# Reordered hand schedule of the prologue, with four combined-weight differences moved from VectorE to a ScalarE negation plus an accumulating DMA

A Trainium2 kernel in Tile, reviewed for correctness before it was run.

## The reference

~~~python
import numpy as np
def setup_inputs():
    B, S, D, K = 8, 4096, 512, 8
    return {
        "x": np.random.randn(B, S, D).astype(np.float32),
        "kernel": np.random.randn(K, D, D).astype(np.float32),
    }
def reference(x, kernel):
    B, S, D = x.shape
    K = kernel.shape[0]
    out = np.zeros_like(x)
    for k in range(K):
        if k == 0:
            shifted = x
        else:
            shifted = np.concatenate([np.zeros((B, k, D), dtype=np.float32), x[:, :-k, :]], axis=1)
        out += np.matmul(shifted, kernel[k])
    return out.astype(np.float32)
import numpy as _np_drawn
_drawn = setup_inputs
def setup_inputs():
    _np_drawn.random.seed(254267279)
    return _drawn()
~~~

## The kernel before

This version passed the check below.

~~~python
from contextlib import ExitStack
import concourse.bass as bass
import concourse.tile as tile
from concourse import bass_utils, mybir
from concourse._compat import with_exitstack
from concourse.masks import make_identity
LO, HI, MID = 0, 1, 2
H1, H0, MI, PL = 0, 1, 2, 3
LEAF = ()
@with_exitstack
def kernel_body(
    ctx: ExitStack,
    tc: tile.TileContext,
    x: bass.AP,
    kernel: bass.AP,
    out: bass.AP,
):
    nc = tc.nc
    B, S, D = x.shape
    K = kernel.shape[0]
    P = 128
    DC = D // P
    RUN = B * S // P
    G = S // RUN
    HEAD, STEP, R = K // 2, 12, 20
    NB = (RUN - HEAD) // STEP
    assert K == 8 and D == 512 and S % RUN == 0 and RUN == HEAD + NB * STEP
    bf = mybir.dt.bfloat16
    f32 = mybir.dt.float32
    ADD = mybir.AluOpType.add
    SUB = mybir.AluOpType.subtract
    MUL = mybir.AluOpType.mult
    PSUM = bass.MemoryType.PSUM
    xr = x.rearrange("b (g t) d -> (b g) t d", t=RUN)
    orr = out.rearrange("b (g t) d -> (b g) t d", t=RUN)
    kr = kernel.rearrange("k (c p) d -> p c k d", p=P)
    wpool = ctx.enter_context(tc.tile_pool(name="w", bufs=1))
    spool = ctx.enter_context(tc.tile_pool(name="s", bufs=1))
    ypool = ctx.enter_context(tc.tile_pool(name="y", bufs=5))
    dpool = ctx.enter_context(tc.tile_pool(name="xd", bufs=RUN // 4 - 3, space=bass.MemoryType.DRAM))
    ppool = ctx.enter_context(tc.tile_pool(name="p", bufs=1, space=PSUM))
    ctx.enter_context(tc.manual_schedule())
    W = {}
    for a in (H1, H0, MI):
        for b_ in (LO, HI, MID):
            for c_ in (LO, HI, MID):
                if a != H0 or b_ == MID or c_ != MID:
                    W[a, b_, c_] = wpool.tile([P, DC, D], bf, name=f"w{a}{b_}{c_}")
    WP = wpool.tile([P, 9 * DC, D], bf, name="w3")
    for i, bc in enumerate(((MID, HI), (MID, LO), (MID, MID), (LO, MID), (HI, MID),
                            (LO, HI), (HI, HI), (LO, LO), (HI, LO))):
        W[(PL, *bc)] = WP[:, DC * i:DC * i + DC]
    XR = spool.tile([P, R, D], bf, name="XR")
    Z = spool.tile([P, 11, D], bf, name="Z")
    SX = [spool.tile([P, 5, D], bf, name=f"S{i}") for i in range(2)]
    F = spool.tile([P, 4, D], bf, name="F")
    AX = [spool.tile([P, 2, D], bf, name=f"A{i}") for i in range(2)]
    DT = spool.tile([P, D], f32, name="DT")
    ident = spool.tile([P, P], bf, name="ident")
    junk = spool.tile([P, 2], bf, name="junk")
    def wide(z):
        return z.bitcast(f32).rearrange("p (t b) d -> p t (b d)", b=2)
    H, zero = WP[:, 0:8], DT.bitcast(bf)[:, 0:D]
    xin = {0: W[MI, MID, MID], 4: W[MI, MID, HI], 8: W[MI, MID, LO]}
    def tt(o, a, b, op):
        nc.vector.tensor_tensor(out=o, in0=a, in1=b, op=op)
    def pair(k):
        return ppool.tile([P, 2, D], f32, name=f"pp{k}")
    def load(o, src):
        nc.gpsimd.dma_start(out=o, in_=src)
    def rows(o, t, n):
        load(o, xr[:, t:t + n, :])
    def transpose(t, src):
        o = place(t)
        nc.sync.dma_start_transpose(
            out=XR[:, o:o + 4, :].rearrange("p j (c m) -> p (j c) m", m=P),
            in_=src.rearrange("p j d -> p (j d)"))
    xd = {}
    def load_x(t):
        if t < RUN:
            xd[t] = dpool.tile([P, 4, D], bf, name="xd")
            rows(xd[t], t, 4)
    def behind(z):
        nc.gpsimd.tensor_copy(out=junk, in_=z[:, 0:2])
    def transpose_x(t):
        if t < RUN:
            transpose(t, xd[t])
    def place(t):
        return (t + 4) % R
    def product(bank, comp, w, start):
        for c in range(DC):
            nc.tensor.matmul(bank, lhsT=comp[:, c * P:(c + 1) * P], rhs=w[:, c, :],
                             start=start and c == 0, stop=c == DC - 1,
                             skip_group_check=True)
    class Node:
        def __init__(self, k, t, a):
            self.k, self.t, self.a = k, t, a
            self.z, self.o = Z, 4 if a in (MI, H0) else 0
            self.leaf = k in LEAF or a == H0
            self.p = {}
    def zsum(o, t0, t1, n, op):
        done = 0
        while done < n:
            p0, p1 = place(t0 + done), place(t1 + done)
            m = min(n - done, R - p0, R - p1)
            tt(Z[:, o + done:o + done + m], XR[:, p0:p0 + m], XR[:, p1:p1 + m], op)
            done += m
    def node_z(n):
        t = n.t
        if n.a == PL:
            zsum(0, t - 3, t + 1, 7, ADD)
        elif n.a == MI:
            zsum(4, t + 1, t - 3, 7, SUB)
        elif n.a == H1:
            zsum(0, t - 7, t + 1, 7, SUB)
        else:
            zsum(7, t, t + 8, 4, SUB)
    def node_A(n):
        tt(AX[n.k % 2], n.z[:, n.o + 2:n.o + 4], n.z[:, n.o + 3:n.o + 5], ADD)
    def node_s(n):
        tt(SX[n.k % 2], n.z[:, n.o:n.o + 5], n.z[:, n.o + 2:n.o + 7], ADD)
    def node_F(n, b_):
        if not n.leaf:
            s = SX[n.k % 2]
            tt(F[:, 2 * b_:2 * b_ + 2], s[:, 2 * b_:2 * b_ + 2], s[:, 2 * b_ + 1:2 * b_ + 3], ADD)
    def comps(n):
        s, a = SX[n.k % 2], AX[n.k % 2]
        return (n.z[:, n.o + 3], [a[:, 0], a[:, 1]], [s[:, j] for j in range(5)],
                [F[:, j] for j in range(4)])
    def node_a1(n):
        n.q = pair(3)
        u, a, _, _ = comps(n)
        if n.leaf:
            product(n.q[:, 1], u, W[n.a, MID, MID], True)
            nc.scalar.mul(out=n.q[:, 0], in_=n.q[:, 1], mul=-1.0)
        else:
            product(n.q[:, 1], a[1], W[n.a, MID, HI], True)
            nc.scalar.copy(out=n.q[:, 0], in_=n.q[:, 1])
    def node_a0(n):
        product(n.q[:, 0], comps(n)[1][0], W[n.a, MID, LO], False)
    def node_u(n):
        u, a, _, _ = comps(n)
        if n.leaf:
            product(n.q[:, 1], a[1], W[n.a, MID, HI], False)
        else:
            product(n.q[:, 1], u, W[n.a, MID, MID], False)
    def node_seed(n, b_):
        n.p[b_] = pair((2 * n.k + b_) % 3)
        o, q = (n.p[b_], n.q) if n.leaf else (n.p[b_][:, 1], n.q[:, 1])
        if b_ == LO:
            nc.scalar.copy(out=o, in_=q)
        else:
            nc.scalar.mul(out=o, in_=q, mul=-1.0)
    def node_dts(n):
        if not n.leaf:
            nc.scalar.copy(out=DT, in_=n.q[:, 0])
    def node_v(n, b_):
        if not n.leaf:
            product(n.p[b_][:, 1], comps(n)[2][1 + 2 * b_], W[n.a, b_, MID], False)
    def node_d(n, b_):
        if n.leaf:
            return
        p = n.p[b_]
        if b_ == LO:
            tt(p[:, 0], DT, p[:, 1], SUB)
        else:
            nc.vector.scalar_tensor_tensor(out=p[:, 0], in0=p[:, 1], scalar=-1.0,
                                           in1=DT, op0=MUL, op1=SUB)
    def node_l(n, b_, j):
        o = n.p[b_][:, j]
        if n.leaf:
            for c_ in (LO, HI):
                product(o, comps(n)[2][2 * b_ + j + c_], W[n.a, b_, c_], False)
        else:
            product(o, comps(n)[3][2 * b_ + j], W[n.a, b_, j], False)
    def store(t, y):
        nc.sync.dma_start(out=orr[:, t:t + 2, :], in_=y)
    cc, dd = {}, {}
    def y_tile():
        return ypool.tile([P, 2, D], f32, name="y")
    def node_e(n, b_):
        p, t = n.p[b_], n.t + 2 * b_
        if n.a == PL:
            cc[b_] = y_tile()
            nc.scalar.mul(out=cc[b_], in_=p, mul=0.5)
        elif n.a == MI:
            dd[b_] = y_tile()
            nc.vector.scalar_tensor_tensor(out=dd[b_], in0=p, scalar=-0.5,
                                           in1=cc[b_], op0=MUL, op1=ADD)
        elif n.a == H1:
            y = y_tile()
            tt(y, p, dd[b_], ADD)
            store(t, y)
        elif n.k == len(nodes) - 1 and b_ == HI:
            for j, eng in enumerate((nc.scalar, nc.sync)):
                tt(dd[b_][:, j], dd[b_][:, j], p[:, j], SUB)
                eng.dma_start(out=orr[:, t + 8 + j, :], in_=dd[b_][:, j])
        else:
            tt(dd[b_], dd[b_], p, SUB)
            store(t + 8, dd[b_])
    def middle(n, b_):
        nc.vector.scalar_tensor_tensor(out=cc[b_], in0=cc[b_], scalar=2.0,
                                       in1=dd[b_], op0=MUL, op1=SUB)
        store(n.t + 4 + 2 * b_, cc[b_])
    def load_w(tap):
        n = K - 1 - tap
        load(W[n >> 2, n >> 1 & 1, n & 1], kr[:, :, tap, :])
    def wsum(a, b_, c_):
        o = W[a, b_, c_]
        if a == MI and b_ != MID and c_ != MID:
            tt(o, W[H0, b_, c_], W[H1, b_, c_], SUB)
        elif b_ == c_ == MID:
            tt(o, W[a, MID, LO], W[a, MID, HI], SUB)
        elif b_ == MID:
            tt(o, W[a, HI, c_], W[a, LO, c_], SUB)
        else:
            tt(o, W[a, b_, LO], W[a, b_, HI], SUB)
    def plus(*which):
        for b_, c_ in which:
            tt(W[PL, b_, c_], W[H0, b_, c_], W[H1, b_, c_], ADD)
    bank = {}
    def fill(pw):
        for h in range(2):
            nc.tensor.matmul(pw[:, h], lhsT=zero[:, 0:P], rhs=zero, start=True, stop=True)
    def transpose_pe(name, k, src, t0, t1):
        o = pair(k).bitcast(bf).rearrange("p a (b d) -> p (a b) d", b=2)
        for t in range(t0, t1):
            for c in range(DC):
                nc.tensor.transpose(o[:, t - t0, c * P:(c + 1) * P], src[:, t, c * P:(c + 1) * P],
                                    ident)
        bank[name] = o[:, 0:t1 - t0]
    def to(z):
        return z.rearrange("p t (c m) -> p t c m", m=P)[:, :, :, 1:P]
    def prev(z):
        return z.rearrange("p t (c m) -> p t c m", m=P)[:, :, :, 0:P - 1]
    def history(eng, t, name):
        z = XR[:, place(t):place(t) + bank[name].shape[1]]
        eng(out=to(z), in_=prev(bank[name]))
        nc.vector.memset(z[:, :, 0:D:G], 0.0)
    def here(eng, t, name, a, b):
        eng(out=XR[:, place(t) + a:place(t) + b], in_=bank[name][:, a:b])
    def load_xin(t, a=0, b=4):
        rows(xin[t][:, a:b], t + a, b - a)
    XF = wide(WP[:, 8:16])
    def cast(eng, a, b):
        eng(out=xin[0][:, a:b], in_=XF[:, a:b])
    def direct(tap, t):
        n = K - 1 - tap
        product(pd[t // 2][:, t % 2], XR[:, place(t - tap)], W[n >> 2, n >> 1 & 1, n & 1], tap == 0)
    def direct_out(b_):
        y = y_tile()
        nc.scalar.copy(out=y, in_=pd[b_])
        store(2 * b_, y)
    def seed_plus(b_, c_):
        nc.scalar.copy(out=W[PL, b_, c_], in_=W[H1, b_, c_])
    def seed_minus(b_, c_):
        nc.scalar.mul(out=W[MI, b_, c_], in_=W[H1, b_, c_], mul=-1.0)
    def add_h0(a, b_, c_):
        nc.gpsimd.dma_start(out=W[a, b_, c_], in_=W[H0, b_, c_], accum_op=ADD)
    def z_rows(n, a, b):
        zsum(a, n.t - 3 + a, n.t + 1 + a, b - a, ADD)
    def s_rows(n, a, b):
        tt(SX[n.k % 2][:, a:b], Z[:, a:b], Z[:, a + 2:b + 2], ADD)
    nodes = [None] + [Node(1 + 4 * k + i, HEAD + STEP * k, a) for k in range(NB)
                      for i, a in enumerate((PL, MI, H1, H0))]
    SLOT = {
        PL: "s l00 F1 a0 l01 u l11 e0 s0 z s1 v0 F0 A x dt d0 v1 d1 l10 a1 e1",
        MI: "s l01 l00 F1 a0 u l11 e0 s0 z s1 dt A F0 v0 x v1 d1 l10 d0 e1 a1",
        H1: "s l00 F1 a0 l01 u l11 s0 dt e0 z s1 A F0 g0 v0 d0 r v1 d1 l10 e1",
        H0: "s l00 F1 b1 l01 a0 u e0 l11 s0 z s1 dt F0 A v0 x d0 g1 v1 d1 l10 a1 e1",
    }
    def step(k):
        cur = nodes[k]
        nxt = nodes[k + 1] if k + 1 < len(nodes) else None
        two = nodes[k + 2] if k + 2 < len(nodes) else None
        def moves():
            if two and two.a == H1:
                transpose_x(two.t + 12)
                transpose_x(two.t + 16)
            elif two and two.a == H0:
                transpose_x(two.t + 20)
        def rows_ahead():
            if two and two.t + 2 * STEP < RUN:
                behind(AX[cur.k % 2][:, 1])
                for t in range(two.t + 2 * STEP, two.t + 3 * STEP, 4):
                    load_x(t)
        acts = {
            "F1": (cur, lambda: node_F(cur, 1)), "F0": (nxt, lambda: node_F(nxt, 0)),
            "s": (nxt, lambda: node_s(nxt)), "z": (two, lambda: node_z(two)), "A": (two, lambda: node_A(two)),
            "l00": (cur, lambda: node_l(cur, 0, LO)), "l01": (cur, lambda: node_l(cur, 0, HI)),
            "l10": (cur, lambda: node_l(cur, 1, LO)), "l11": (cur, lambda: node_l(cur, 1, HI)),
            "a0": (nxt, lambda: node_a0(nxt)), "u": (nxt, lambda: node_u(nxt)),
            "a1": (two, lambda: node_a1(two)), "b1": (nxt, lambda: node_a1(nxt)),
            "s0": (nxt, lambda: node_seed(nxt, 0)), "s1": (nxt, lambda: node_seed(nxt, 1)),
            "dt": (nxt, lambda: node_dts(nxt)),
            "v0": (nxt, lambda: node_v(nxt, 0)), "v1": (nxt, lambda: node_v(nxt, 1)),
            "d0": (nxt, lambda: node_d(nxt, 0)), "d1": (nxt, lambda: node_d(nxt, 1)),
            "e0": (cur, lambda: node_e(cur, 0)), "e1": (cur, lambda: node_e(cur, 1)),
            "x": (cur, moves), "r": (cur, rows_ahead), "g0": (cur, lambda: middle(cur, 0)), "g1": (cur, lambda: middle(cur, 1)),
        }
        return acts
    def go(k, name):
        there, act = step(k)[name]
        if there:
            act()
    pd = {0: pair(0), 1: pair(1)}
    load_w(0)
    rows(H[:, 4:8], RUN - 4, 4)
    make_identity(nc, ident)
    nc.vector.memset(zero, 0.0)
    nc.sync.dma_start(out=XF, in_=xr[:, 0:4, :])
    cast(nc.vector.tensor_copy, 2, 4)
    for k in range(7):
        fill(pair(2 + k % 2))
    go(3, "v1")
    cast(nc.scalar.copy, 0, 2)
    transpose_pe("x0", 2, xin[0], 0, 4)
    load_w(4)
    here(nc.scalar.copy, 0, "x0", 2, 4)
    go(3, "d0")
    load_w(5)
    load_w(1)
    here(nc.scalar.copy, 0, "x0", 0, 2)
    fill(pair(3))
    load_w(7)
    fill(pair(3))
    direct(0, 3)
    direct(0, 2)
    fill(pair(2))
    transpose_pe("h4", 3, H, 4, 8)
    history(nc.scalar.copy, -4, "h4")
    load_w(3)
    plus((HI, HI))
    wsum(H1, HI, MID)
    wsum(MI, HI, HI)
    plus((HI, LO))
    wsum(MI, HI, LO)
    direct(0, 1)
    direct(0, 0)
    direct(4, 3)
    fill(pair(2))
    wsum(PL, HI, MID)
    direct(4, 0)
    direct(4, 2)
    direct(4, 1)
    wsum(H1, MID, LO)
    wsum(MI, HI, MID)
    plus((LO, LO))
    direct(5, 3)
    wsum(MI, LO, LO)
    wsum(PL, MID, LO)
    load_w(6)
    direct(1, 0)
    rows(H[:, 1:4], RUN - 7, 3)
    direct(1, 3)
    direct(5, 1)
    direct(5, 2)
    direct(1, 1)
    direct(7, 3)
    direct(1, 2)
    direct(3, 3)
    direct(3, 2)
    direct(3, 0)
    wsum(H0, MID, LO)
    load_w(2)
    load_xin(4)
    wsum(H1, LO, MID)
    wsum(H1, MID, HI)
    wsum(H1, MID, MID)
    direct(6, 2)
    direct(3, 1)
    transpose_pe("h3", 2, H, 1, 4)
    history(nc.scalar.copy, -7, "h3")
    direct(6, 3)
    load_xin(8, 0, 2)
    direct(2, 2)
    direct(7, 2)
    plus((LO, HI))
    direct(2, 0)
    transpose_pe("x4", 3, xin[4], 0, 4)
    direct(2, 1)
    direct(7, 0)
    load_xin(8, 2, 4)
    wsum(PL, MID, HI)
    transpose_pe("x8", 2, xin[8], 0, 2)
    here(nc.scalar.copy, 4, "x4", 0, 2)
    here(nc.scalar.copy, 4, "x4", 2, 4)
    fill(pair(3))
    transpose_pe("x9", 2, xin[8], 2, 4)
    direct(7, 1)
    direct(6, 1)
    wsum(MI, LO, HI)
    direct(5, 0)
    wsum(PL, LO, MID)
    direct(6, 0)
    load_x(12)
    here(nc.scalar.copy, 8, "x8", 0, 2)
    wsum(MI, MID, HI)
    wsum(PL, MID, MID)
    wsum(MI, LO, MID)
    z_rows(nodes[1], 0, 5)
    load_x(16)
    node_A(nodes[1])
    here(nc.scalar.copy, 10, "x9", 0, 2)
    z_rows(nodes[1], 5, 7)
    fill(pair(2))
    go(4, "F1")
    direct_out(0)
    node_a1(nodes[1])
    load_x(20)
    load_x(24)
    s_rows(nodes[1], 0, 3)
    direct(2, 3)
    node_u(nodes[1])
    node_seed(nodes[1], 0)
    node_seed(nodes[1], 1)
    node_a0(nodes[1])
    node_dts(nodes[1])
    s_rows(nodes[1], 3, 5)
    transpose_x(12)
    node_z(nodes[2])
    node_A(nodes[2])
    node_F(nodes[1], 0)
    node_v(nodes[1], 0)
    node_d(nodes[1], 0)
    go(1, "F1")
    node_v(nodes[1], 1)
    node_d(nodes[1], 1)
    wsum(MI, MID, LO)
    wsum(MI, MID, MID)
    node_a1(nodes[2])
    direct_out(1)
    go(1, "l00")
    go(1, "s")
    go(1, "l01")
    go(1, "e0")
    go(1, "a0")
    go(1, "dt")
    go(1, "u")
    go(1, "s0")
    go(1, "z")
    go(1, "F0")
    go(1, "A")
    go(1, "l11")
    go(1, "s1")
    load_x(28)
    go(1, "l10")
    go(1, "v0")
    load_x(32)
    go(1, "v1")
    go(3, "F0")
    go(1, "d0")
    go(2, "F1")
    go(1, "e1")
    wsum(H0, MID, HI)
    go(1, "a1")
    go(1, "d1")
    go(2, "s")
    go(2, "l00")
    go(2, "l01")
    go(2, "a0")
    go(3, "v0")
    go(2, "dt")
    go(2, "e0")
    go(2, "z")
    go(2, "u")
    go(2, "s0")
    go(2, "l10")
    go(2, "s1")
    go(1, "x")
    go(2, "x")
    wsum(H0, MID, MID)
    go(2, "F0")
    go(2, "v0")
    go(2, "d0")
    go(2, "v1")
    go(2, "d1")
    go(2, "a1")
    go(2, "l11")
    go(2, "A")
    go(3, "l00")
    go(3, "F1")
    go(3, "l01")
    go(3, "u")
    go(2, "e1")
    go(3, "e0")
    go(3, "a0")
    go(3, "s0")
    go(3, "l10")
    go(3, "s")
    go(3, "z")
    go(3, "A")
    go(3, "l11")
    go(3, "e1")
    go(4, "l01")
    go(3, "s1")
    go(3, "d1")
    go(4, "l00")
    go(4, "s")
    go(3, "dt")
    go(4, "b1")
    go(4, "l10")
    go(3, "g0")
    go(4, "u")
    go(4, "x")
    go(4, "e0")
    load_x(36)
    go(4, "s0")
    go(4, "a0")
    go(4, "s1")
    go(4, "F0")
    go(4, "dt")
    go(4, "z")
    go(4, "A")
    go(4, "v0")
    go(4, "l11")
    go(3, "r")
    go(4, "g1")
    go(4, "v1")
    go(4, "d0")
    go(4, "e1")
    go(4, "a1")
    go(4, "d1")
    for k in range(5, len(nodes)):
        for name in SLOT[nodes[k].a].split():
            go(k, name)
_INS = ['x', 'kernel']
_OUTS = [((8, 4096, 512), 'float32')]
def kernel(**inputs):
    import numpy as _np
    import concourse.bacc as _bacc
    import concourse.tile as _tile
    from concourse import mybir as _mybir
    from concourse.bass_utils import run_bass_kernel_spmd as _run
    nc = _bacc.Bacc("TRN2", target_bir_lowering=False, num_devices=1)
    arrays, args = {}, []
    for name in _INS:
        a = _np.ascontiguousarray(inputs[name])
        if a.dtype.kind in "iu":
            a = a.astype(_np.int64)
        arrays[f"in_{name}_dram"] = a
        args.append(nc.dram_tensor(f"in_{name}_dram", a.shape, _mybir.dt.from_np(a.dtype), kind="ExternalInput").ap())
    for i, (shape, dtype) in enumerate(_OUTS):
        dt = _mybir.dt.from_np(_np.dtype(dtype))
        args.append(nc.dram_tensor(f"out_{i}_dram", shape, dt, kind="ExternalOutput").ap())
    with _tile.TileContext(nc) as tc:
        kernel_body(tc, *args)
    r = _run(nc, [arrays], core_ids=[0])
    got = tuple(r.results[0][f"out_{i}_dram"] for i in range(len(_OUTS)))
    return got[0]
~~~

## The change

The change re-sequences the start-up phase, from the first loads through node 4, so that rows, history, direct taps, weight combinations and the first four nodes overlap better. To relieve VectorE, four combined weights (`H0,MID,HI`, `H0,MID,LO`, `H1,LO,MID`, `H0,MID,MID`) are built in two steps. `wminus` writes the negated second term on ScalarE, and `wplus` adds the first term with an accumulating GpSimd DMA. A shared `terms` helper gives the operands to `wsum`, `wminus` and `wplus`, and the steady-state loop from node 5 on is unchanged.

~~~diff
--- before.py
+++ after.py
@@ -204,18 +204,23 @@
         store(n.t + 4 + 2 * b_, cc[b_])
     def load_w(tap):
         n = K - 1 - tap
         load(W[n >> 2, n >> 1 & 1, n & 1], kr[:, :, tap, :])
+    def terms(a, b_, c_):
+        if a == MI and b_ != MID and c_ != MID:
+            return W[H0, b_, c_], W[H1, b_, c_]
+        if b_ == c_ == MID:
+            return W[a, MID, LO], W[a, MID, HI]
+        if b_ == MID:
+            return W[a, HI, c_], W[a, LO, c_]
+        return W[a, b_, LO], W[a, b_, HI]
     def wsum(a, b_, c_):
-        o = W[a, b_, c_]
-        if a == MI and b_ != MID and c_ != MID:
-            tt(o, W[H0, b_, c_], W[H1, b_, c_], SUB)
-        elif b_ == c_ == MID:
-            tt(o, W[a, MID, LO], W[a, MID, HI], SUB)
-        elif b_ == MID:
-            tt(o, W[a, HI, c_], W[a, LO, c_], SUB)
-        else:
-            tt(o, W[a, b_, LO], W[a, b_, HI], SUB)
+        p, m = terms(a, b_, c_)
+        tt(W[a, b_, c_], p, m, SUB)
+    def wminus(a, b_, c_):
+        nc.scalar.mul(out=W[a, b_, c_], in_=terms(a, b_, c_)[1], mul=-1.0)
+    def wplus(a, b_, c_):
+        nc.gpsimd.dma_start(out=W[a, b_, c_], in_=terms(a, b_, c_)[0], accum_op=ADD)
     def plus(*which):
         for b_, c_ in which:
             tt(W[PL, b_, c_], W[H0, b_, c_], W[H1, b_, c_], ADD)
     bank = {}
@@ -250,14 +255,8 @@
     def direct_out(b_):
         y = y_tile()
         nc.scalar.copy(out=y, in_=pd[b_])
         store(2 * b_, y)
-    def seed_plus(b_, c_):
-        nc.scalar.copy(out=W[PL, b_, c_], in_=W[H1, b_, c_])
-    def seed_minus(b_, c_):
-        nc.scalar.mul(out=W[MI, b_, c_], in_=W[H1, b_, c_], mul=-1.0)
-    def add_h0(a, b_, c_):
-        nc.gpsimd.dma_start(out=W[a, b_, c_], in_=W[H0, b_, c_], accum_op=ADD)
     def z_rows(n, a, b):
         zsum(a, n.t - 3 + a, n.t + 1 + a, b - a, ADD)
     def s_rows(n, a, b):
         tt(SX[n.k % 2][:, a:b], Z[:, a:b], Z[:, a + 2:b + 2], ADD)
@@ -303,225 +302,229 @@
         there, act = step(k)[name]
         if there:
             act()
     pd = {0: pair(0), 1: pair(1)}
-    load_w(0)
-    rows(H[:, 4:8], RUN - 4, 4)
+    nc.vector.memset(zero, 0.0)
     make_identity(nc, ident)
-    nc.vector.memset(zero, 0.0)
     nc.sync.dma_start(out=XF, in_=xr[:, 0:4, :])
-    cast(nc.vector.tensor_copy, 2, 4)
+    go(3, "v0")
     for k in range(7):
         fill(pair(2 + k % 2))
-    go(3, "v1")
+    fill(pair(3))
+    cast(nc.vector.tensor_copy, 2, 4)
+    rows(H[:, 4:8], RUN - 4, 4)
     cast(nc.scalar.copy, 0, 2)
     transpose_pe("x0", 2, xin[0], 0, 4)
+    here(nc.scalar.copy, 0, "x0", 0, 2)
+    load_w(0)
+    here(nc.scalar.copy, 0, "x0", 2, 4)
+    fill(pair(3))
+    transpose_pe("h4", 3, H, 4, 8)
+    fill(pair(2))
+    direct(0, 1)
+    rows(H[:, 1:4], RUN - 7, 3)
+    fill(pair(2))
+    transpose_pe("h3", 2, H, 1, 4)
+    history(nc.scalar.copy, -4, "h4")
+    direct(0, 2)
+    history(nc.scalar.copy, -7, "h3")
+    load_w(1)
+    direct(0, 3)
+    direct(0, 0)
+    direct(1, 0)
+    go(3, "v1")
     load_w(4)
-    here(nc.scalar.copy, 0, "x0", 2, 4)
+    load_w(5)
+    wsum(MI, HI, HI)
+    plus((HI, HI))
+    direct(1, 1)
+    direct(1, 2)
+    direct(4, 2)
+    wsum(H1, HI, MID)
+    direct(4, 0)
+    direct(4, 3)
+    wsum(MI, HI, LO)
+    direct(4, 1)
+    direct(5, 2)
+    direct(5, 0)
+    load_xin(4)
+    transpose_pe("x4", 3, xin[4], 0, 4)
+    go(4, "x")
+    here(nc.scalar.copy, 4, "x4", 0, 2)
+    load_xin(8, 0, 2)
     go(3, "d0")
-    load_w(5)
-    load_w(1)
-    here(nc.scalar.copy, 0, "x0", 0, 2)
+    transpose_pe("x8", 2, xin[8], 0, 2)
+    direct(1, 3)
+    load_xin(8, 2, 4)
+    transpose_pe("x9", 2, xin[8], 2, 4)
+    here(nc.scalar.copy, 4, "x4", 2, 4)
+    direct(5, 1)
     fill(pair(3))
-    load_w(7)
-    fill(pair(3))
-    direct(0, 3)
-    direct(0, 2)
-    fill(pair(2))
-    transpose_pe("h4", 3, H, 4, 8)
-    history(nc.scalar.copy, -4, "h4")
-    load_w(3)
-    plus((HI, HI))
-    wsum(H1, HI, MID)
-    wsum(MI, HI, HI)
+    load_w(2)
     plus((HI, LO))
-    wsum(MI, HI, LO)
-    direct(0, 1)
-    direct(0, 0)
-    direct(4, 3)
-    fill(pair(2))
+    wsum(MI, HI, MID)
+    direct(2, 2)
+    direct(2, 1)
+    here(nc.scalar.copy, 8, "x8", 0, 2)
     wsum(PL, HI, MID)
-    direct(4, 0)
-    direct(4, 2)
-    direct(4, 1)
-    wsum(H1, MID, LO)
-    wsum(MI, HI, MID)
-    plus((LO, LO))
-    direct(5, 3)
-    wsum(MI, LO, LO)
-    wsum(PL, MID, LO)
-    load_w(6)
-    direct(1, 0)
-    rows(H[:, 1:4], RUN - 7, 3)
-    direct(1, 3)
-    direct(5, 1)
-    direct(5, 2)
-    direct(1, 1)
-    direct(7, 3)
-    direct(1, 2)
-    direct(3, 3)
-    direct(3, 2)
-    direct(3, 0)
-    wsum(H0, MID, LO)
-    load_w(2)
-    load_xin(4)
-    wsum(H1, LO, MID)
-    wsum(H1, MID, HI)
-    wsum(H1, MID, MID)
-    direct(6, 2)
-    direct(3, 1)
-    transpose_pe("h3", 2, H, 1, 4)
-    history(nc.scalar.copy, -7, "h3")
-    direct(6, 3)
-    load_xin(8, 0, 2)
-    direct(2, 2)
-    direct(7, 2)
-    plus((LO, HI))
-    direct(2, 0)
-    transpose_pe("x4", 3, xin[4], 0, 4)
-    direct(2, 1)
-    direct(7, 0)
-    load_xin(8, 2, 4)
-    wsum(PL, MID, HI)
-    transpose_pe("x8", 2, xin[8], 0, 2)
-    here(nc.scalar.copy, 4, "x4", 0, 2)
-    here(nc.scalar.copy, 4, "x4", 2, 4)
-    fill(pair(3))
-    transpose_pe("x9", 2, xin[8], 2, 4)
-    direct(7, 1)
-    direct(6, 1)
-    wsum(MI, LO, HI)
-    direct(5, 0)
-    wsum(PL, LO, MID)
-    direct(6, 0)
-    load_x(12)
-    here(nc.scalar.copy, 8, "x8", 0, 2)
-    wsum(MI, MID, HI)
-    wsum(PL, MID, MID)
-    wsum(MI, LO, MID)
     z_rows(nodes[1], 0, 5)
-    load_x(16)
-    node_A(nodes[1])
+    direct(2, 3)
     here(nc.scalar.copy, 10, "x9", 0, 2)
     z_rows(nodes[1], 5, 7)
+    s_rows(nodes[1], 3, 5)
     fill(pair(2))
-    go(4, "F1")
+    wminus(H0, MID, HI)
+    load_w(6)
+    s_rows(nodes[1], 0, 3)
+    node_F(nodes[1], 0)
+    load_w(3)
+    node_A(nodes[1])
+    plus((LO, HI))
+    load_w(7)
+    direct(2, 0)
+    wplus(H0, MID, HI)
+    direct(6, 2)
+    wsum(PL, MID, HI)
+    direct(6, 3)
+    node_z(nodes[2])
+    direct(3, 1)
+    wminus(H1, LO, MID)
+    wsum(MI, LO, HI)
+    direct(6, 0)
+    node_A(nodes[2])
+    wminus(H0, MID, LO)
+    plus((LO, LO))
+    wsum(PL, MID, LO)
+    wplus(H0, MID, LO)
+    node_a1(nodes[1])
+    direct(5, 3)
+    direct(7, 0)
+    wsum(PL, MID, MID)
+    direct(3, 0)
+    wplus(H1, LO, MID)
+    direct(3, 3)
+    direct(6, 1)
+    wsum(PL, LO, MID)
+    wsum(MI, LO, LO)
+    direct(7, 1)
+    wsum(H1, MID, HI)
+    node_u(nodes[1])
+    load_x(12)
+    go(3, "d1")
+    wsum(MI, MID, LO)
+    node_a0(nodes[1])
+    direct(3, 2)
     direct_out(0)
-    node_a1(nodes[1])
-    load_x(20)
-    load_x(24)
-    s_rows(nodes[1], 0, 3)
-    direct(2, 3)
-    node_u(nodes[1])
+    node_seed(nodes[1], 1)
+    go(1, "s")
+    node_dts(nodes[1])
+    direct(7, 2)
     node_seed(nodes[1], 0)
-    node_seed(nodes[1], 1)
-    node_a0(nodes[1])
-    node_dts(nodes[1])
-    s_rows(nodes[1], 3, 5)
-    transpose_x(12)
-    node_z(nodes[2])
-    node_A(nodes[2])
-    node_F(nodes[1], 0)
     node_v(nodes[1], 0)
+    wsum(MI, MID, HI)
+    node_a1(nodes[2])
+    node_v(nodes[1], 1)
     node_d(nodes[1], 0)
+    wsum(MI, MID, MID)
     go(1, "F1")
-    node_v(nodes[1], 1)
+    go(1, "z")
+    direct(7, 3)
+    go(1, "A")
+    go(1, "l01")
+    go(1, "u")
+    go(1, "l00")
+    direct_out(1)
+    go(1, "s0")
     node_d(nodes[1], 1)
-    wsum(MI, MID, LO)
-    wsum(MI, MID, MID)
-    node_a1(nodes[2])
-    direct_out(1)
-    go(1, "l00")
-    go(1, "s")
-    go(1, "l01")
-    go(1, "e0")
     go(1, "a0")
     go(1, "dt")
-    go(1, "u")
-    go(1, "s0")
-    go(1, "z")
-    go(1, "F0")
-    go(1, "A")
+    go(1, "e0")
     go(1, "l11")
+    transpose_x(12)
+    wsum(MI, LO, MID)
+    wsum(H1, MID, LO)
     go(1, "s1")
-    load_x(28)
+    wsum(H1, MID, MID)
+    load_x(16)
     go(1, "l10")
     go(1, "v0")
-    load_x(32)
+    go(1, "a1")
+    go(1, "d0")
+    go(1, "F0")
     go(1, "v1")
+    load_x(20)
+    go(1, "e1")
+    wminus(H0, MID, MID)
+    go(2, "u")
+    go(1, "d1")
+    wplus(H0, MID, MID)
+    go(2, "s0")
+    go(2, "a0")
+    go(2, "s")
     go(3, "F0")
-    go(1, "d0")
+    go(2, "l00")
     go(2, "F1")
-    go(1, "e1")
-    wsum(H0, MID, HI)
-    go(1, "a1")
-    go(1, "d1")
-    go(2, "s")
-    go(2, "l00")
+    go(2, "z")
+    go(2, "dt")
     go(2, "l01")
-    go(2, "a0")
-    go(3, "v0")
-    go(2, "dt")
-    go(2, "e0")
-    go(2, "z")
-    go(2, "u")
-    go(2, "s0")
-    go(2, "l10")
-    go(2, "s1")
-    go(1, "x")
-    go(2, "x")
-    wsum(H0, MID, MID)
     go(2, "F0")
     go(2, "v0")
     go(2, "d0")
-    go(2, "v1")
-    go(2, "d1")
-    go(2, "a1")
+    go(2, "l10")
+    go(2, "e0")
+    go(1, "x")
+    go(3, "s")
     go(2, "l11")
+    go(2, "s1")
     go(2, "A")
     go(3, "l00")
+    go(3, "l01")
+    go(2, "a1")
+    go(2, "v1")
+    go(2, "e1")
     go(3, "F1")
-    go(3, "l01")
+    go(3, "a0")
+    go(2, "d1")
+    go(3, "e0")
     go(3, "u")
-    go(2, "e1")
-    go(3, "e0")
-    go(3, "a0")
+    go(3, "s1")
+    go(3, "z")
+    go(4, "s")
+    go(3, "A")
+    go(3, "l10")
+    go(3, "dt")
+    go(3, "l11")
+    go(4, "z")
+    load_x(24)
+    load_x(28)
+    go(4, "F0")
+    go(2, "x")
+    go(3, "g0")
+    load_x(32)
     go(3, "s0")
-    go(3, "l10")
-    go(3, "s")
-    go(3, "z")
-    go(3, "A")
-    go(3, "l11")
     go(3, "e1")
+    go(4, "l11")
+    go(4, "l10")
+    go(4, "l00")
+    go(4, "b1")
     go(4, "l01")
-    go(3, "s1")
-    go(3, "d1")
-    go(4, "l00")
-    go(4, "s")
-    go(3, "dt")
-    go(4, "b1")
-    go(4, "l10")
-    go(3, "g0")
     go(4, "u")
-    go(4, "x")
+    go(4, "a0")
+    go(4, "s0")
     go(4, "e0")
+    go(4, "g1")
+    go(4, "s1")
+    go(4, "v0")
+    go(4, "A")
+    go(4, "v1")
+    go(4, "dt")
+    go(4, "d0")
+    go(4, "F1")
     load_x(36)
-    go(4, "s0")
-    go(4, "a0")
-    go(4, "s1")
-    go(4, "F0")
-    go(4, "dt")
-    go(4, "z")
-    go(4, "A")
-    go(4, "v0")
-    go(4, "l11")
+    go(4, "d1")
     go(3, "r")
-    go(4, "g1")
-    go(4, "v1")
-    go(4, "d0")
+    go(4, "a1")
     go(4, "e1")
-    go(4, "a1")
-    go(4, "d1")
     for k in range(5, len(nodes)):
         for name in SLOT[nodes[k].a].split():
             go(k, name)
 _INS = ['x', 'kernel']
~~~

## The check

The check is the build for the chip, then a run in the instruction-level simulator with its race detector on. The run must end, and the outputs must be finite and agree with the reference within bounds. The ways it can end:

A. it passes
B. a data race: two accesses to the same memory (SBUF, PSUM or DRAM) that nothing orders, a PSUM bank conflict among them
C. a semaphore race: a wait that different increments can meet, or an increment or clear that is not ordered with a wait and can change what the wait sees
D. deadlock or hang: instructions wait on each other for ever, whether the build finds the cycle, the simulator stops, or the run times out
E. NaN or inf turns up in an output or on the way
F. wrong values: finite, but they differ from the reference by more than the check allows
G. a read of memory that was never written or still holds another tile's data, or an access out of bounds
H. the build refuses the kernel: no space, an operand or instruction that the hardware rules do not allow, or a check of the builder such as low-precision accumulation
I. the chip stops the program with an error

## The review, before the run

Under the manual schedule, each engine follows the written order and data dependencies follow program order. The risks are therefore a use written before its producer, an alias overwritten early, a slot cycle, or a PSUM bank whose written-bits are clear.

**Accumulating DMA (least trusted).** `terms` returns the same operands and order as the old `wsum`.
- `wminus(H0, MID, HI)` follows `load_w(2)`, and its `wplus` adds tap 0.
- `wminus(H1, LO, MID)` follows `load_w(6)`, and its `wplus` follows `load_w(7)`.
- `wminus(H0, MID, LO)` follows `load_w(3)`, and its `wplus` adds tap 1.
- `wminus(H0, MID, MID)` reads `W[H0,MID,HI]` after that tile's `wplus`. The final add of `W[H0,MID,LO]` precedes `go(2, "a1")`, the first reader.

Each destination is written by ScalarE, then by the DMA, then read, so tracked dependencies order all three. The Trainium skill's DMA page allows accumulation only from GpSimd, and `wplus` issues there. Each row is 4·512 = 2048 bf16 elements, equal to that page's limit. Negation is exact, so the rounding matches a subtract. The removed `add_h0` had the same form but was never called, so builder acceptance is not proven by the earlier pass.

**Direct taps.** All 32 `direct` calls are present. For each t, `direct(0, t)` comes first with `start`. Every tap's `load_w` and XR row precede its use. Both rows of `pd[0]` are complete before `direct_out(0)`, and `direct(7, 3)` precedes `direct_out(1)`.

**PSUM slots.**
- `pp0`: `direct_out(0)`, then `node_seed(nodes[1], 1)`; node 1 `e1` before node 3 `s0`; node 3 `e0` before node 4 `s1`.
- `pp1`: `direct_out(1)` before `go(1, "s0")`; node 2 `e0` before `go(2, "s1")`; node 3 `e1` before `go(4, "s0")`.
- `pp2`: node 1 `e0` before `go(1, "s1")`; node 2 `e1` before `go(3, "s0")`; node 4 `e0` before `go(4, "s1")`.
- `pp3`: every `a1`/`b1` follows both seeds and any `dt` of the earlier node.

One inversion exists. The x9 transposes take `pp2` before `here(..., 8, "x8", ...)` is written. TensorE waits for that ScalarE copy. The only ScalarE work between them is an x4 copy that needs earlier transposes, so there is no cycle. The earlier version had the same inversion.

**Written-bits.** The skill's PSUM page says a 2-byte transpose clears the bank's bits. `fill(pair(3))` follows x4 and `fill(pair(2))` follows x9, both before accumulation into seeded data. `zero` shares memory with `DT`, and the last fill precedes `node_dts(nodes[1])`.

**Aliases.** H rows are transposed before `wsum(PL, MID, HI)` and `wsum(PL, MID, LO)`. XF is cast before `PL,MID,MID` and `PL,LO,MID` are written. All three `xin` tiles are transposed before the `MI,MID,*` sums.

**Z, SX, AX, F, DT.**
- MI's z overwrites Z[4:11] after node 1's s and A; node 1's u is Z[3].
- H1's z follows `node_u(nodes[1])` and node 2's s and A; node 2's u is Z[7], read before H0's z.
- Node 5's z follows node 4's s and A; node 6's z follows node 5's s and A.
- F halves are rewritten only after the matching `l` calls. DT is rewritten only after both `d` calls.

**XR ring.** `transpose_x(12)` overwrites places 16–19 after `direct(7, 2)` read 19. Rows 16 and 20 land after node 3's z and `direct(7, 3)`. Row 24 lands after node 4's z. Every `load_x` precedes its transpose, and 12 to 48 are loaded once each.

**Outputs.** Twelve y tiles through node 6 fit five slots, since each reused slot's store is already issued. `g0` and `g1` read `dd` before node 4 subtracts. All SLOT entries for nodes 1–4 are done; `go(4, "x")`, `go(3, "v0")` and similar calls do nothing.

A 0.87, B 0.02, C 0.01, D 0.03, E 0.01, F 0.02, G 0.01, H 0.02, I 0.01

Forecast: A

## The result

The version passed the check. It also gave the right result on a Trainium2 chip.

## Which parts matter

Each of these was run through the same check:

- the change without its part at lines 254 to 259 (from `def seed_plus(b_, c_):`) of the kernel before: passed the check
- the change without its part at lines 307 to 472 (from `load_w(0)`) of the kernel before: gave wrong values ("output 0 (8, 4096, 512): relative error 7.684e-02 (under 2e-2 is asked for); farthest at (6, 10, 303): -359.63787841796875 for -159.64584350585938")

## Why

The version passed, so the explanation rests on the order of the new listing. Neither reduced run isolates a single hazard of it.

**Weights built in two steps.** `wminus` writes the whole destination on ScalarE, and `wplus` then accumulates into it:

`nc.gpsimd.dma_start(out=W[a, b_, c_], in_=terms(a, b_, c_)[0], accum_op=ADD)`

- The deepest chain is `wminus(H0, MID, MID)` then `wplus(H0, MID, MID)`. It reads `W[H0,MID,HI]` and `W[H0,MID,LO]`, which are themselves finished by earlier `wplus` calls.
- The first reader of the result is `go(2, "a1")`, which runs `node_a1` for node 4. It stands after the add in the listing.
- Dependencies tracked on the tiles turn that order into waits. The waits are needed because the Trainium skill's DMA page says DMAs on one queue are not ordered by completion, and that an accumulate reads its destination and writes it later.
- A reader written between `wminus` and `wplus` would have used the negated term without the other, giving finite wrong values (not run).
- `terms(a, b_, c_)[1]` is negated and `[0]` is added, as in `tt(W[a, b_, c_], p, m, SUB)`. Exchanging the indices would flip the sign (not run).

**PSUM bank `pp2`.** The x9 transposes stand before `here(nc.scalar.copy, 8, "x8", 0, 2)`, so they wait for a reader that comes later in the code. That copy needs only the x8 transposes, already issued on TensorE. The x4 copies before it on ScalarE also have their data. No cycle closes. Had that copy needed a product behind x9 on TensorE, there would have been one (not run).

**Written-bits.** A 2-byte transpose clears the bank's bits. `fill(pair(3))` after x4 and `fill(pair(2))` after x9 set them again before later products add to ScalarE or VectorE seeds. Without the fills those products would overwrite the seeds (not run).

**Ring and aliases.** `transpose_x(12)` takes places 16 to 19 after `direct(7, 2)` has read place 19. The H rows, `XF` and the three `xin` tiles are all consumed before the weight sums overwrite them.

**The reduced runs.** Leaving out the part at 254 to 259 keeps `seed_plus`, `seed_minus` and `add_h0`. Nothing calls them, so a pass is expected.

Restoring the old lines 307 to 472 gave wrong values. Counting lines, that part ends at `wsum(H0, MID, MID)`. The run therefore appears to join the old opening to the new tail after `go(2, "F0")`, `go(2, "v0")` and `go(2, "d0")`. The old opening already contains `go(2, "l10")`, and the new tail contains it again.

`l10` of node 2 is an accumulating product into `p[1][:, 0]`, so it is added twice. That value reaches `dd[1][:, 0]` and output rows 6, 10 and 14 of each 256-row run. Row 10 is stored by `middle` at `n.t + 4 + 2` with `n.t` equal to 4. The farthest reported error is at (6, 10, 303), which fits.

The repeated `go(2, "e0")` and `go(2, "s1")` recompute the same values by reading, which is not run separately. So this run shows that the two halves of the listing belong together, not that the old order is unsound.

**Not settled.** No run removes one `fill`, moves one `wplus`, or restores `wsum` alone. How the DMA rounds its bf16 add is shown only as staying within the bound.

## On a chip

The version also gave the right result on a Trainium2 chip, so the new accumulating DMAs and PSUM order held there. By the skill's DMA page, nothing guards the destination between an accumulate's read and its write, so in general a kernel of this form depends on the completion waits. How often it was run on the chip is not shown.

## The review in hindsight

The forecast was right. The deciding step was following each `wminus`/`wplus` pair to its operands, and the last pair to its first reader: "The final add of `W[H0,MID,LO]` precedes `go(2, "a1")`, the first reader." The x9 and x8 inversion was also closed properly, by asking what ScalarE needs before the late copy.

One inference went too far: "Negation is exact, so the rounding matches a subtract." Exact negation does not establish how the DMA's bf16 add rounds, and no line or page quoted shows it. The pass shows agreement within the bound, not identical rounding.

The review stated fairly that the builder had not yet accepted this accumulating form, since `add_h0` was never called. Of the direct taps and node stages it said that all are present or done, and did not say that each appears exactly once. The run with lines 307 to 472 restored is consistent with a doubled `go(2, "l10")`, so that count deserved to be stated.

## What to carry to other kernels

When a hand schedule is reordered, count every accumulating call as well as checking its position: one product added twice gives finite wrong values, as the run with lines 307 to 472 restored most likely shows. When a subtraction becomes a negation plus an accumulating DMA, check that every reader stands after the add and that something makes it wait for the DMA's completion, because the DMA page gives the completion semaphore as the ordering a kernel author has. Where one-buffer PSUM tiles are read after the next tile's writes in code order, list what the late reader needs before ruling out a cycle.
